# A change to a kernel

A Trainium2 kernel in raw Bass. Each change is traced through the code before it is run; then its result is given, and at the end why.

## The inputs

From the reference program:

~~~python
D_MODEL = 1024
BATCH = 1
SEQ = 256
DEPTH = 1
HEAD_DIM = 64
N_MOBA_HEADS = 6
N_DIL_HEADS = 6
N_MEM_HEADS = 4
N_MEM = 256
MOBA_BLOCK = 256
MOBA_TOPK = 3
MOBA_QCHUNK = 128
DIL_PATTERNS = ((128, 1), (512, 4), (2048, 16))
DIL_BLOCK = 128
D_FF = 2816
CONV_WIDTH = 3
ROPE_THETA = 10000.0
EPS = 1e-6
N_BRANCHES = 3
MOBA_W = N_MOBA_HEADS * HEAD_DIM
DIL_W = N_DIL_HEADS * HEAD_DIM
MEM_W = N_MEM_HEADS * HEAD_DIM
IN_COLS = 3 * MOBA_W + 3 * DIL_W + MEM_W + N_BRANCHES * D_MODEL
DEPTH_2 = 2
D_MIX = D_MODEL
ATT_HEADS = 8
ATT_HD = 64
D_ATT = ATT_HEADS * ATT_HD
D_CONV = 256
CONV_GROUPS = 4
CONV_K = 31
D_RNN = 256
RNN_BLOCKS = 4
RNN_BD = D_RNN // RNN_BLOCKS
RNN_CONV_K = 4
RG_C = 8.0
Q_BLOCK = 128
Q0, Q1 = 0, D_ATT
K0, K1 = Q1, Q1 + D_ATT
V0, V1 = K1, K1 + D_ATT
F0, F1 = V1, V1 + ATT_HEADS
C0, C1 = F1, F1 + 2 * D_CONV
R0, R1 = C1, C1 + D_RNN
G0, G1 = R1, R1 + D_RNN
N_IN = G1
PEER_HEADS = 8
N_KEYS = 128
N_EXPERTS = N_KEYS * N_KEYS
D_KEY = 256
TOPK = 16
def setup_inputs(seed=0):
    out = dict(first_inputs(seed))
    for name, value in second_inputs(seed + 1).items():
        if name != "x":
            out[name + "_2"] = value
    return out
def setup_inputs(seed=0):
    import zlib
    import numpy as np
    out = dict(_drawn_inputs(seed))
    spreads = {}
    factors = {'mix_norm_g': 4.765,
     'mem_norm_g': 8.0,
     'moba_q_norm_g': 8.0,
     'moba_k_norm_g': 8.0,
     'dil_q_norm_g': 8.0,
     'dil_k_norm_g': 8.0,
     'mem_q_norm_g': 8.0,
     'mem_k_norm_g': 8.0,
     'ffn_norm_g': 2.737,
     'ffn_conv_b': 4.315,
     'norm1_g_2': 5.037,
     'conv_dw_b_2': 32.623,
     'conv_ln_g_2': 53.928,
     'conv_ln_b_2': 58.96,
     'rg_conv_b_2': 3.269,
     'rg_b_r_2': 39.494,
     'rg_b_i_2': 34.232,
     'norm2_g_2': 39.928,
     'final_g_2': 35.173}
    for name, (base, spread) in spreads.items():
        noise = np.random.default_rng([zlib.crc32(name.encode()), seed]).standard_normal(out[name].shape)
        drawn = base * np.exp(spread * noise) if base else spread * noise
        out[name] = __import__('jax').numpy.asarray(drawn.astype(out[name].dtype))
    for name, factor in factors.items():
        out[name] = (out[name] * factor).astype(out[name].dtype)
    return out
~~~

## The kernel

This version passes the check below. Parts that the changes do not touch are left out, as marked.

~~~python
from contextlib import ExitStack
import numpy as np
import concourse.bass as bass
from concourse import mybir
ALU = mybir.AluOpType
ACT = mybir.ActivationFunctionType
AX = mybir.AxisListType.X
F32 = mybir.dt.float32
I32 = mybir.dt.int32
U32 = mybir.dt.uint32
P = 128
EPS = 1e-6
# ... lines 13 to 20 left out
NRING, NLATE = 6, 3
# ... lines 22 to 29 left out
HEADS = ((0, 12), (12, 24), (24, None))
B_HEAD, B_N2, B_FIN, B_END = 0, 384, 384 + 2048, 384 + 3072
S_QKV, S_GATE, S_MEM, S_BRANCH, S_OUT, S_UP, S_DOWN, S_MIX, S_END = 0, 10, 22, 24, 30, 34, 56, 67, 111
ORDER = [(0, 0), (0, 1), (1, 0), (1, 1)]
class Name:
    def __init__(self, key):
        self.key = key
# ... lines 37 to 46 left out
    def up(self, name, *key):
        if self.by_name:
            return self.name(name, *key)
        n = self.counts[name] = self.counts.get(name, 0) + 1
        assert self.values.setdefault((name, key), n) == n, (name, key)
        return self.sem(name), 1
    def at(self, name, *key):
        if self.by_name:
            return self.name(name, *key)
        return self.sem(name), self.values.get((name, key), 1)
# ... lines 57 to 59 left out
    def up(self):
        self.n += 1
        return self.sem, 1
    def now(self):
        return self.sem, self.n
# ... lines 65 to 67 left out
    def wait_ge(self, sem, value):
        if isinstance(sem, Name):
            self.eng.wait_ge(sem, value)
        elif self.seen.get(id(sem), 0) < value:
            self.eng.wait_ge(sem, value)
            self.seen[id(sem)] = value
# ... lines 74 to 90 left out
    def wait_ge(self, sem, value):
        if isinstance(sem, Name):
            self.way.append(("wait", sem.key))
        return self
    def then_inc(self, sem, value):
        if isinstance(sem, Name):
            self.way.append(("signal", sem.key))
        return self
    def matmul(self, out, lhsT, rhs, **k):
        return self.run(max(0.24, 0.03 + 0.00176 * wide(rhs)) * (0.75 if lhsT.shape[0] <= 64 else 1.0))
    def transpose(self, out, src, ident):
        return self.run(0.16)
    def activation(self, out, src, func, **k):
        own = func not in (ACT.Copy, ACT.Identity, ACT.Square)
        return self.run(0.22 + 0.00073 * wide(src) + 0.19 * ("accum_out" in k), (ACT.Exp if func == ACT.Tanh else func) if own else None)
# ... lines 106 to 117 left out
        self.bank, self.S, self.T, self.O = order, S, T, O
        self.scr, self.hT, self.tmp = scr, hT, tmp
# ... lines 120 to 145 left out
def program(nc, T, out):
    ctx = ExitStack()
    with ctx:
# ... lines 149 to 151 left out
        up, at = sig.up, sig.at
# ... lines 153 to 169 left out
        scr = sb("scr", 2816)
        keep = sb("keep", 2630)
        mixs = sb("mixs", 1024)
        tmp = sb("tmp", 3072)
        junk = sb("junk", 1024)
# ... lines 175 to 181 left out
        def bank(i):
            return psum[:, 512 * i:512 * i + 512]
# ... lines 184 to 194 left out
        kk4 = kk[:, :].rearrange("p (a h n) -> p a h n", a=2, h=8)
# ... lines 196 to 206 left out
        row_y = [osb[:, 1024 * t:1024 * t + 1024] for t in range(2)]
        top = sm[:, 0:256].rearrange("p (a h k) -> p a h k", a=2, h=8)
        topi = smi[:, 0:256].rearrange("p (a h k) -> p a h k", a=2, h=8)
        topf = junk[:, 0:256].rearrange("p (a h k) -> p a h k", a=2, h=8)
        best = sm[:, 256:384].rearrange("p (h k) -> p h k", h=8)
        besti = smi[:, 256:384].rearrange("p (h k) -> p h k", h=8)
        hilo = smi[:, 384:512]
        hf = junk[:, 256:512].rearrange("p (a h k) -> p a h k", a=2, h=8)
# ... lines 215 to 222 left out
        def pair(i):
# ... lines 224 to 229 left out
            at_ = (less[0] + i - 7) % NRING
# ... lines 231 to 235 left out
        def four(b):
            return bank(b).rearrange("p (b t) -> p b t", b=4)
# ... lines 238 to 248 left out
        room = {
            "B0": Room(range(8), (0, 6), (2,), (4,), scr, hT, tmp),
            "M00": Room((0, 1, 2, 3, 0, 1, 2, 3), (0,), (2,), (3,), arena[:, 0:2816], arena[:, 3072:5120], arena[:, 5120:8192]),
            "B1": Room((4, 5, 6, 7, 4, 5, 6, 7), (4,), (6,), (7,), scr, hT, tmp),
        }
        for m in ("M01", "M10", "M11"):
            room[m] = Room((4, 5, 1, 3, 4, 5, 6, 7), (4, 6), (1,), (3,), scr, hT, tmp)
        BEFORE = {"B0": (None, None), "M00": (0, None), "B1": (0, None), "M01": (1, "M00"), "M10": (1, "M01"), "M11": (1, "M10")}
        def places(s, t):
            raw = room[s].scr[:, 0:1792]
            return [(0, 768, raw[:, 0:768]), (768, 384, v1[:, t, 0:384]), (1152, 768, raw[:, 768:1536]),
                    (1920, 384, v1[:, t, 384:768]), (2304, 256, raw[:, 1536:1792])]
        def pieces(s, t, c):
            for first, width, to in places(s, t):
                a0, a1 = max(first, 512 * c), min(first + width, 512 * c + 512)
                if a0 < a1:
                    yield to[:, a0 - first:a1 - first], slice(a0 - 512 * c, a1 - 512 * c)
        def segments(s, t):
            raw = room[s].scr
# ... lines 268 to 278 left out
        def qT1(s):
            return room[s].scr[:, 1792:2816].rearrange("p (b t) -> p b t", b=8)
        def hT_tile(s):
            return room[s].hT[:, 0:1024].rearrange("p (k t) -> p k t", k=8)
        def hT_edge(s):
            return room[s].hT[:, 0:1040].rearrange("p (k t) -> p k t", k=8)
# ... lines 285 to 295 left out
        def mixer_units(s, t):
            scr_, nk = room[s].scr, 128 * (t + 1)
            qT = scr_[:, 1024:1536].rearrange("p (b t) -> p b t", b=4)
            Lh = scr_[0:104, 1536:2048].rearrange("p (h t) -> p h t", h=4)
# ... lines 300 to 306 left out
            nk = u.nk
            s3 = psum[:, 512 * n:512 * n + 1024].rearrange("p (h k) -> p h k", h=2)[:, :, 0:nk]
            return (s3, sm_.rearrange("p (h k) -> p h k", h=2)[:, :, 0:nk], e_.rearrange("p (h k) -> p h k", h=2)[:, :, 0:nk])
# ... lines 310 to 315 stand in the diff
            return n in vector_pairs
        def diags_of(n):
            return diags(on_tensor.get(n, 0) % 4)
        plan, gathers, takes, consumed = {e: [] for e in ENGINES}, [], [], {}
        ways, paced = {}, {}
        def measure(stage, meter):
            found = {}
            for s in STAGES:
                found[s], r = [], None
                while r != "end":
# ... lines 326 to 328 left out
                    for key in list(consumed.values())[known:]:
                        last = [way for way in found[s] if ("signal", key) in way][-1]
                        last.append(("used", key))
            consumed.clear()
            return found
        def make_plan():
# ... lines 335 to 344 left out
                    us = [sum(w[1] for w in way if w[0] == "run") for way in ways[e][s]]
                    left_of[e, s] = [sum(us[i:]) for i in range(len(us) + 1)]
# ... lines 347 to 354 stand in the diff
                asleep.discard("DMA")
            def load_slabs():
# ... lines 357 to 378 left out
            def ready(keys):
                return max((seen[k] for k in keys), default=0.0) if all(k in seen for k in keys) else None
            def step_ready(e, s):
                keys = []
                for what, *arg in ways[e][s][at_step[e, s]]:
                    if what == "run":
                        break
                    if what == "wait":
                        keys.append(arg[0])
                    if what == "take":
                        load_slabs()
                        keys.append(("slab", taken[0]))
                return ready(keys)
            def late():
# ... lines 393 to 395 left out
                left = sum(left_of[e, s][at_step[e, s]] for s in (("B1", "M01"), ("M01", "Q01", "M10"), ("M10", "Q10", "M11"))[tile] for e in ENGINES)
                return (128 * tile + 128 - counts["dot"]) * T_PACE < left
            def wish(e, s, i):
                if s == "Q00":
                    tile = ORDER.index((int(s[1]), int(s[2])))
                    routed = sum(1 for hh in range(4) if ("routed", *ORDER[tile], hh) in seen)
                    return 0.9 if len(gathers) > 128 * tile + 32 * routed - T_AHEAD else 1.5
                if e == "PE" and s == "M00" and at_step["PE", "B1"] < T_HEAD:
                    return 1.3
                return 1 + 0.01 * i
            def choices(e, now):
                full = sum(1 for n in landed if landed[n] <= now)
                tight = full >= sum(1 for key in slots.values() if key in seen or key[0] == "taken") - T_KEEP
                first = 0 if tight and not late() else 2
# ... lines 410 to 416 left out
                if e == "DVE":
                    n = counts["dot"]
                    if n < len(gathers):
                        l, t = ORDER[n // 128]
                        yield ready([("landed", n), ("xn", l, t)]), first, ("dot", n)
                if e == "ACT":
                    n = counts["weigh"]
                    if n < len(gathers):
                        keys = [("dot", n), ("gated", *ORDER[n // 128], n % 128 // 32)]
                        yield ready(keys), first, ("weigh", n)
                if e in waiting and waiting[e]:
# ... lines 428 to 434 stand in the diff
                        keys = [("weight", n)] if kind == "down" else [("down_mm", n)]
                        yield ready(keys), first + 0.1 if kind == "down" else -1, (kind, n)
# ... lines 437 to 459 left out
                        way += [("wait", ("down_mm", m)) for m in tensor[-4:-3]]
# ... lines 461 to 555 left out
        def tensor_program(pe, measured=False):
            w = Waits(pe)
            bank_free = {i: None for i in range(8)}
            def wait_bank(b):
                if bank_free[b] is not None:
                    w.wait_ge(*bank_free[b])
# ... lines 562 to 590 left out
            def feature_tile(s, b, hT_, name, *key):
                for i in range(4):
                    if i % 2 == 0:
                        weights, n = take(s)
                        wk = blocks_of(weights, 8, 256)
                    if i == 0:
                        wait_bank(b)
                    for k in range(8):
                        ins = pe.matmul(bank(b)[:, 128 * i:128 * i + 128], wk[:, k, 128 * (i % 2):128 * (i % 2) + 128], hT_[:, k, :],
                                        start=(k == 0), stop=(k == 7))
                    if i == 1:
                        ins.then_inc(*up("half", name, *key))
                        consumed[n] = ("half", name, *key)
                    if i == 3:
                        ins.then_inc(*up(name, *key))
                        consumed[n] = (name, *key)
                    yield 1
# ... lines 608 to 670 left out
            def begin(s):
# ... lines 672 to 674 left out
                if m is not None:
                    w.wait_ge(*at("gated", int(m[1]), int(m[2]), 3))
                    w.wait_ge(*at("qp", m, 3))
            def block(t):
                s = "B%d" % t
                r = room[s]
                b_, scr_, hTt, hTe = r.bank, r.scr, hT_tile(s), hT_edge(s)
# ... lines 682 to 735 left out
                yield from turn_tile(s, scr_[:, 0:1024], b_[6:8], "turned_a", at("att_out", s, 2), "o")
                for br, (kb, k0) in enumerate(((3, 0), (3, 3), (2, 6))):
                    if t:
                        for h in range(2):
                            yield from token_tile(s, b_[h], hTt, "gates", t, 2 * br + h)
                            bank_free[b_[h]] = at("gates_out", t, 2 * br + h)
                    for h in range(2):
# ... lines 743 to 753 left out
                        bank_free[b] = at("branch_out", t, br, h)
                        yield
                yield from turn_tile(s, scr_[:, 0:1024], b_[6:8], "turned_a", at("merged", t, 1), "m")
                w.wait_ge(*at("turned_a", s, "m", 1))
                for c in range(2):
                    yield from token_tile(s, b_[c], hTt, "wout", s, c)
                    bank_free[b_[c]] = at("wout_x", s, c)
# ... lines 761 to 763 left out
                yield from turn_tile(s, scr_[:, 1024:2048], b_[6:8], "turned_v", at("scaled", s, "f"), "f")
                w.wait_ge(*at("turned_v", s, "f", 1))
                for f in range(22):
# ... lines 767 to 778 left out
                    bank_free[b] = at("ffn_conv", t, f, 1)
# ... lines 780 to 794 left out
                for h in range(2):
                    bank_free[b_[6 + h]] = at("ffn_x", t, h)
            def first_gates():
                b_, hTt = room["B0"].bank, hT_tile("B0")
                w.wait_ge(*at("turned_v", "B0", "h", 1))
                for c in range(6):
                    after = at("gates_out", 0, c - 2) if c > 1 else at("mem_out", 1, 1) if c else at("turned_v", "B0", "h", 1)
                    yield from token_tile("G0", (b_[5], b_[3])[c % 2], hTt, "gates", 0, c, after=after)
# ... lines 803 to 812 stand in the diff
                yield
                yield from turn_tile(s, scr_[:, 0:1024], b_[6:8], "turned_v", at("scaled", s, "h"), "h")
                w.wait_ge(*at("turned_v", s, "h", 1))
                b = b_[0]
                yield from feature_tile(s, b, hTt, "conv_in", s)
                bank_free[b] = at("ypad", s)
                b = b_[1]
                yield from feature_tile(s, b, hTt, "rnn_in", s)
                bank_free[b] = at("xpad", s)
# ... lines 822 to 824 left out
                for k in range(8):
                    ins = pe.matmul(bank(b)[0:104, 0:128], wf3[:, k, :], hTt[:, k, :], start=(k == 0), stop=(k == 7))
                ins.then_inc(*up("forget", s))
                bank_free[b] = at("forget_out", s)
                yield
                yield from feature_tile(s, b_[0], hTt, "q", s)
                bank_free[b_[0]] = at("q_out", s)
                yield from feature_tile(s, b_[1], hTt, "k", s)
                bank_free[b_[1]] = at("k_out", s)
# ... lines 834 to 842 left out
                bank_free[b] = at("ln_var", s)
                yield
                yield from token_tile(s, b_[2], hTt, "v", s)
                bank_free[b_[2]] = at("v_out", s)
# ... lines 847 to 852 left out
                for i in range(4):
                    ins = pe.transpose(bank(b)[:, 128 * i:128 * i + 128], scr_[:, 128 * i:128 * i + 128], ident)
                ins.then_inc(*up("o_turn", s))
                bank_free[b] = at("o_out", s)
# ... lines 857 to 860 left out
                for c in range(2):
                    b = b_[6 + c]
                    yield from token_tile(s, b, mixT, "wout", s, c)
                    bank_free[b] = at("wout_x", s, c)
                    yield
                yield
                yield
# ... lines 868 to 889 stand in the diff
                w.wait_ge(*at("rnn_ri", s, 3))
                w.wait_ge(*at("yc", s, 1))
# ... lines 892 to 901 left out
            def down(n):
# ... lines 903 to 912 left out
                if k == 127:
                    for h in range(2):
                        bank_free[ADD[h]] = at("peer_x", n // 128, h)
# ... lines 916 to 930 left out
        def scalar_program(act, measured=False):
# ... lines 932 to 946 left out
            def turn_tile(s, key, banks, dst):
                for h in range(2):
                    if dst is not None:
                        w.wait_ge(*at("turn", s, key, h))
                        act.activation(dst[:, 4 * h:4 * h + 4, :], four(banks[h]), ACT.Copy).then_inc(*up("turned_a", s, key, h))
                    yield
                yield
            def attention(s, t, units, *free):
                r = room[s]
                for i in range(len(units) + 2):
# ... lines 957 to 973 left out
                    if 1 <= i <= len(units):
# ... lines 975 to 979 left out
                        act.activation(r.tmps[4 + j % 2][:, 0:256 * nb], bank(r.T[j % len(r.T)])[:, 0:256 * nb],
                                       ACT.Copy).then_inc(*up("att_p", s, j))
# ... lines 982 to 984 left out
            def begin(s):
                t, m = BEFORE[s]
                if t is not None:
# ... lines 988 to 994 stand in the diff
                    w.wait_ge(*at("angle", a))
                    act.activation(ang[:, a], ang[:, a], ACT.Sin).then_inc(*up("sine", a))
            def block(t):
                s = "B%d" % t
                r = room[s]
                b_, scr_, hTt = r.bank, r.scr, hT_tile(s)
                begin(s)
                yield from rms_tile(s, scr_[:, 0:1024], "h", (sig.sem("l_x%d" % t), 16))
# ... lines 1003 to 1007 left out
                def head_roots(g):
                    first, last = HEADS[g][0], HEADS[g][1] or (36 if t == 0 else 28)
                    root(s, "heads%d" % g, sm[:, 920 + first:920 + last])
                for c in range(5):
# ... lines 1012 to 1022 left out
                    for i, (d, of) in enumerate(pieces(s, t, c)):
                        act.activation(d, bank(b_[c % 2])[:, of], ACT.Copy, scale=sm[:, 641 + 3 * t:642 + 3 * t]).then_inc(*up("qkv_out", t, c, i))
# ... lines 1025 to 1028 left out
                if t == 0:
                    for u in range(2):
                        yield from turn_tile(s, "m%d" % u, b_[6:8], None)
                    for u in range(2):
# ... lines 1033 to 1035 left out
                        act.activation(mem_k[:, u, :], b[:, 0:256], ACT.Copy, scale=sm[:, 10 + u:11 + u]).then_inc(*up("mem_out", u, 0))
                        act.activation(v1[:, u, 768:1024], b[:, 256:512], ACT.Copy, scale=sm[:, 10 + u:11 + u]).then_inc(*up("mem_out", u, 1))
                        yield
                def heads():
                    head_roots(2)
                    yield
                    for i, (blocks, dst) in enumerate(query_key_groups(s, t)):
                        n = len(blocks)
                        w.wait_ge(*at("qk_turn", t, i))
                        act.activation(dst, bank(b_[i % 2])[:, 0:128 * n].rearrange("p (b t) -> p b t", b=n),
                                       ACT.Copy).then_inc(*up("qk_out", t, i))
                        yield
                    if t == 0:
                        w.wait_ge(*at("qk_turn", t, 4))
                        act.activation(k1T[:, 6:8, :].rearrange("p b t -> p (b t)"), bank(b_[0]), ACT.Copy).then_inc(*up("qk_out", t, 4))
# ... lines 1051 to 1090 left out
            def first_gates():
                b_ = room["B0"].bank
# ... lines 1093 to 1098 left out
            def mixer(l, t):
# ... lines 1100 to 1102 left out
                r = room[s]
                b_, scr_, tmp_, hTt = r.bank, r.scr, r.tmp, hT_tile(s)
                qT = scr_[:, 1024:1536].rearrange("p (b t) -> p b t", b=4)
                fa, fe = scr_[0:104, 2176:2304], scr_[0:104, 2304:2432]
                mixT = r.hT[:, 1024:2048].rearrange("p (k t) -> p k t", k=8)
                qp = tmp_[:, 0:2048].rearrange("p (b t) -> p b t", b=16)
                begin(s)
                yield from rms_tile(s, scr_[:, 0:1024], "h", at("ffn_x", t, 1) if l == 0 else at("peer_x", t, 1))
# ... lines 1111 to 1125 left out
                act.activation(qT, four(b_[0]), ACT.Copy).then_inc(*up("q_out", s))
                yield
                w.wait_ge(*at("k", s))
                act.activation(kT[:, :, tok], four(b_[1]), ACT.Copy).then_inc(*up("k_out", s))
                yield
                w.wait_ge(*at("v", s))
                act.activation(v23[:, t, :], bank(b_[2]), ACT.Copy).then_inc(*up("v_out", s))
# ... lines 1133 to 1135 left out
                act.activation(mixT[:, 0:4, :], four(b_[0]), ACT.Copy).then_inc(*up("o_out", s))
# ... lines 1137 to 1142 left out
                yield from rms_tile(s, row_y[t], "x", *before)
                yield
                yield from turn_tile(s, "x", b_[6:8], hTt)
                for c in range(4):
                    for _ in range(4):
# ... lines 1148 to 1154 stand in the diff
                yield from route(l, t, 0)
            def route(l, t, hh):
                s = "M%d%d" % (l, t)
                gt = gate[t][:, 32 * hh:32 * hh + 32]
                w.wait_ge(*at("gate_diff", s, hh))
                act.activation(gt, gt, ACT.Exp).then_inc(*up("gate_exp", s, hh))
                yield
            def rest(l, t):
                for hh in range(1, 4):
                    yield from route(l, t, hh)
            def recurrence(l, t):
                s = "M%d%d" % (l, t)
                lv = V_L + L_END * l
                nl, ii, aa, tt = (row_y[t][:, 256 * i:256 * i + 256] for i in range(4))
# ... lines 1169 to 1173 left out
                for g in range(2):
                    for bl in range(2):
                        c = lv + (L_BR, L_BI)[g] + bl
                        cols_ = slice(256 * g + 128 * bl, 256 * g + 128 * bl + 128)
                        act.activation(row_y[t][:, cols_], bank(room[s].bank[3])[:, cols_], ACT.Sigmoid,
# ... lines 1179 to 1186 left out
            def convolution(l, t):
                s = "M%d%d" % (l, t)
                lv = V_L + L_END * l
                mixT = room[s].hT[:, 1024:2048].rearrange("p (k t) -> p k t", k=8)
                root(s, "ln", junk[:, 256:384])
# ... lines 1192 to 1197 left out
            def weigh(n):
# ... lines 1199 to 1204 left out
                act.activation(wn, wn, ACT.Copy, scale=gate[t][:, k:k + 1]).then_inc(*up("weight", n))
# ... lines 1206 to 1211 left out
                act.activation(diags_of(n), ident, ACT.Copy, scale=wn).then_inc(*up("diag", n))
            def finish(t):
                s = "F%d" % t
                yield from rms_tile(s, row_y[t], "y", at("peer_x", 2 + t, 1), at("dot", 256 + 128 * t + 127))
# ... lines 1216 to 1228 left out
        def vector_program(v, measured=False):
            w = Waits(v)
            own = Steps(sig.sem("v_step"))
# ... lines 1232 to 1253 left out
            def turn_tile(s, key, gain, banks, dst):
                for h in range(2):
                    if gain is not None:
                        g_ = gain[:, 4 * h:4 * h + 4].unsqueeze(2).to_broadcast([P, 4, 128])
                        w.wait_ge(*at("turn", s, key, h))
                        w.wait_ge(sig.sem("l_v"), 16)
                        v.tensor_tensor(dst[:, 4 * h:4 * h + 4, :], four(banks[h]), g_, ALU.mult).then_inc(*up("turned_v", s, key, h))
                    yield
                yield
            def attention(s, t, units, out):
                r = room[s]
                for i in range(len(units) + 2):
# ... lines 1266 to 1295 left out
                    if i >= 2 and units[i - 2].last:
# ... lines 1297 to 1308 left out
                        v.tensor_tensor(y3, o3, dd.unsqueeze(2).to_broadcast([P, n, 64]), ALU.mult).then_inc(*up("att_out", s, u.n))
                    if i >= 2:
                        yield
            def begin(s):
                t, m = BEFORE[s]
                if t is not None:
# ... lines 1315 to 1321 stand in the diff
                w.wait_ge(*own.now())
                v.reciprocal(z, z).then_inc(*own.up())
                w.wait_ge(*own.now())
# ... lines 1325 to 1334 left out
            def rotary():
                ang = junk[:, 0:128].rearrange("p (a t f) -> p a t f", a=2, t=2)
                kf = junk[:, 128:256].rearrange("p (a t f) -> p a t f", a=2, t=2)
# ... lines 1338 to 1370 left out
            def block(t):
                s = "B%d" % t
                r = room[s]
                b_, scr_, hTt, hTe = r.bank, r.scr, hT_tile(s), hT_edge(s)
                merged, xs2 = scr_[:, 0:1024], scr_[:, 1024:2048]
                act = scr_[:, 0:2816].rearrange("p (f t) -> p f t", f=22)
# ... lines 1377 to 1379 left out
                yield from turn_tile(s, "h", vecs[:, V_MIX:V_MIX + 8], b_[6:8], hTt)
                segs = segments(s, t)
                nh = 36 if t == 0 else 28
                sq = [r.tmp[:, 384 * i:384 * i + 384] for i in range(8)]
                squared = {}
                def sums(g, *after):
                    first, last = HEADS[g][0], HEADS[g][1] or nh
                    hs, hy, ht = (sm[:, 880 + 40 * i + first:880 + 40 * i + last] for i in range(3))
                    for i, (u, v3, n, place, gain) in enumerate(segs):
# ... lines 1389 to 1397 left out
                        v.tensor_reduce(hs[:, place - first:place - first + n], q3, AX, ALU.add).then_inc(*own.up())
# ... lines 1399 to 1404 left out
                def norms(g):
                    first, last = HEADS[g][0], HEADS[g][1] or nh
# ... lines 1407 to 1456 left out
                def heads():
# ... lines 1458 to 1462 left out
                    yield from attention(s, t, block_units(s, t), scr_)
# ... lines 1464 to 1506 left out
                for f in range(22):
                    b, u = bank(b_[f % 4]), r.tmp[:, 256 * (f % 4):256 * (f % 4) + 256]
# ... lines 1509 to 1524 left out
                w.wait_ge(*at("ffn_down", t, 10))
                for h in range(2):
# ... lines 1527 to 1535 stand in the diff
                    for _, _, src in found:
                        rr_.append(rests[turns[0] % 4][:, 0:src.shape[-1]])
                        turns[0] += 1
                    firsts = []
                    for val, _, src in found:
                        v.max(val[:, 0:8], src).then_inc(*own.up())
                        firsts.append(own.now())
                    for (val, idx, src), done in zip(found, firsts):
                        w.wait_ge(*done)
                        v.max_index(idx[:, 0:8], val[:, 0:8], src).then_inc(*own.up())
                    w.wait_ge(*own.now())
                    for i, ((val, _, src), rest) in enumerate(zip(found, rr_)):
                        v.match_replace(rest, val[:, 0:8], src, -3e38).then_inc(*up(name, *key, i))
                    firsts = []
                    for i, ((val, _, src), rest) in enumerate(zip(found, rr_)):
                        w.wait_ge(*at(name, *key, i))
                        v.max(val[:, 8:16], rest).then_inc(*own.up())
                        firsts.append(own.now())
                    for (val, idx, src), rest, done in zip(found, rr_, firsts):
                        w.wait_ge(*done)
# ... lines 1556 to 1589 stand in the diff
                    yield
                    w.wait_ge(*own.now())
                    v.tensor_tensor(oh, oh, topf[:, a, hs_].unsqueeze(2).to_broadcast([P, 2, 16, 16]), ALU.mult).then_inc(*own.up())
                    yield
                    w.wait_ge(*own.now())
# ... lines 1595 to 1601 stand in the diff
                v.tensor_tensor(eidx[:, cols_], e1, e2, ALU.add).then_inc(*up("routed", l, t, hh))
                gt = gate[t][:, 32 * hh:32 * hh + 32]
                g3 = gt.rearrange("p (h k) -> p h k", h=2)
                gs = sm[:, 720 + 2 * hh:722 + 2 * hh]
                v.tensor_tensor(g3, best[:, hs_], best[:, hs_, 0:1].to_broadcast([P, 2, 16]), ALU.subtract).then_inc(*up("gate_diff", s, hh))
                yield
                w.wait_ge(*at("gate_exp", s, hh))
# ... lines 1609 to 1612 left out
                v.tensor_tensor(g3, g3, gs.unsqueeze(2).to_broadcast([P, 2, 16]), ALU.mult).then_inc(*up("gated", l, t, hh))
                yield
            def rest(l, t):
                w.wait_ge(*at("gated", l, t, 0))
                for hh in range(1, 4):
                    yield from route(l, t, hh)
            def mixer(l, t):
# ... lines 1620 to 1623 left out
                r = room[s]
                b_, scr_, tmp_, hTt = r.bank, r.scr, r.tmp, hT_tile(s)
                xs = scr_[:, 0:1024]
                Lh = scr_[0:104, 1536:2048].rearrange("p (h t) -> p h t", h=4)
                fz, fa, fe, f1, f2, f3 = (scr_[0:104, 2048 + 128 * i:2176 + 128 * i] for i in range(6))
# ... lines 1629 to 1634 left out
                yield from turn_tile(s, "h", vecs[:, V_N1 + 8 * l:V_N1 + 8 * l + 8], b_[6:8], hTt)
# ... lines 1636 to 1682 left out
                v.scalar_tensor_tensor(fz, fz, 0.0, f3, ALU.min, ALU.subtract).then_inc(*own.up())
# ... lines 1684 to 1696 left out
                yield from attention(s, t, mixer_units(s, t), scr_)
# ... lines 1698 to 1704 left out
                xn = row_y[t]
# ... lines 1706 to 1710 left out
                yield from turn_tile(s, "x", None, b_[6:8], None)
                for _ in range(16):
                    yield 1
# ... lines 1714 to 1720 stand in the diff
                i, c = slot_of.get(n, 0), 128 * t + k
                w.wait_ge(sig.sem("row%d" % i), landed_at.get(n, 16))
                w.wait_ge(*at("xn", l, t))
                row = pair(i)[:, 0:1024]
                v.tensor_tensor_reduce(out=row, in0=row, in1=row_y[t], scale=1.0, scalar=0.0, op0=ALU.mult, op1=ALU.add,
                                       accum_out=hid[:, c:c + 1]).then_inc(*up("dot", n))
            def down(n):
# ... lines 1728 to 1730 left out
                if last[0] // 128 == n // 128:
                    w.wait_ge(*at("accumulate", last[0]))
                v.scalar_tensor_tensor(x3[:, t, :], pair(slot_of.get(n, 0))[:, 1024:2048], wexp[:, c:c + 1], x3[:, t, :], ALU.mult,
                                       ALU.add).then_inc(*up("accumulate", n))
                last[0] = n
            def close(n):
                t = ORDER[n // 128][1]
                w.wait_ge(*at("down_mm", n))
                if last[0] // 128 == n // 128:
                    w.wait_ge(*at("accumulate", last[0]))
                for h in range(2):
                    add_to_x(t, h, ADD[h], "peer_x", n // 128, h)
            def recurrence(l, t):
                s = "M%d%d" % (l, t)
                l0, l1, l2, l3, l4 = (sm[:, 700 + 2 * i:702 + 2 * i] for i in range(5))
                nl, ii, aa, tt = (row_y[t][:, 256 * i:256 * i + 256] for i in range(4))
                dd = junk[:, 768:1024]
                mixT = room[s].hT[:, 1024:2048].rearrange("p (k t) -> p k t", k=8)
# ... lines 1749 to 1781 left out
            def convolution(l, t):
# ... lines 1783 to 1803 left out
                b = bank(room[s].bank[3])[:, 0:128]
                mean, var, rr, r2 = (junk[:, 128 * i:128 * i + 128] for i in range(4))
                sq3 = junk[:, 512:768]
# ... lines 1807 to 1809 left out
                v.tensor_tensor(b2(yc), b2(yc), mean.unsqueeze(1).to_broadcast([P, 2, 128]), ALU.subtract).then_inc(*own.up())
# ... lines 1811 to 1820 left out
                v.tensor_tensor(b2(yc), b2(yc), rr.unsqueeze(1).to_broadcast([P, 2, 128]), ALU.mult).then_inc(*up("ln_out", s))
                yield
            def finish(t):
                s, y = "F%d" % t, row_y[t]
# ... lines 1825 to 1829 left out
            last = [-1]
# ... lines 1831 to 1846 left out
        def gather_program(pool):
            w = Waits(pool)
            held = {}
            for n, i in gathers:
                (l, t), k = ORDER[n // 128], n % 128
# ... lines 1852 to 1859 stand in the diff
                    w.wait_ge(*at(*consumed.get(less[0] - NRING + i - 7, ("ffn_down", 1, 10))))
                w.wait_ge(*at("routed", l, t, k // 32))
# ... lines 1862 to 1866 left out
        def load_program(sp):
            w = Waits(sp)
            count = [0]
            def slab(i, width=SLOT):
                n = count[0]
                count[0] += 1
                if n >= NRING:
                    w.wait_ge(*at(*consumed.get(before(n), ("ffn_down", 1, 10))))
# ... lines 1875 to 1881 stand in the diff
                sp.dma_start(rgw[:, :], T["rgw"][l]).then_inc(sig.sem("l_rg"), 16)
                if l:
                    w.wait_ge(*at("forget", "M01"))
# ... lines 1885 to 1888 left out
            x_in = T["x"].rearrange("(t p) d -> p t d", p=P)
            def block(t):
# ... lines 1891 to 1894 left out
                for c in range(10):
                    slab(S_QKV + c)
                    if t == 0 and c == 3:
# ... lines 1898 to 1900 left out
                        sp.dma_start(mem3, T["mem"].rearrange("(t p) d -> p t d", p=P)).then_inc(sig.sem("l_m"), 16)
# ... lines 1902 to 1949 left out
            for t in range(2):
                w.wait_ge(*at("y", t))
                sp.dma_start(o3[:, t, :], row_y[t]).then_inc(sig.sem("l_out"), 16)
# ... lines 1953 to 1991 left out
    for at, m in ((K_MC, np.where(causal, 0.0, NEG)), (K_MD, np.where(counts > 0, 0.0, NEG)), (K_CD, counts)):
# ... lines 1993 to 1997 left out
        at = 64 * (h % 2) + h
        c[at + 32, K_SEL + h // 2] = 8.0
        c[at, K_SEL + 5 + h // 2] = 1.0
    for at in (0, 64):
# ... lines 2002 to 2004 left out
def kernel(**inputs):
# ... lines 2006 to 2016 left out
        for at in (0, 32, 64, 96):
# ... lines 2018 to 2032 left out
    keys = np.stack([a["peer_k1_2"], a["peer_k2_2"]], axis=1).transpose(0, 4, 1, 2, 3).reshape(2, P, 2048)
# ... lines 2034 to 2054 left out
    up = a["w_ffn_up"][0]
# ... lines 2056 to 2086 left out
~~~

## The check

Each version is built for the chip and then run in the instruction-level simulator with its race detector on. The run must end, and the outputs must be finite and agree with the reference within bounds. A version can fail by a data race, a semaphore race, a deadlock, NaN or inf, wrong values, a read of memory that it has not written, or a refusal by the build. The simulator fills memory that was never written with NaN and refuses most reads of bytes that still belong to an earlier tile. The race detector takes semaphore waits and drains, with what follows from them, as order. Queue order serves between TensorE's matmuls and transposes, except in the row-tile case below; on another engine it does not order a compute instruction's write after an earlier compute instruction's read, whatever the distance. It also counts as data races, when nothing orders them, two engines on one PSUM bank and 32-partition quadrant, reads included; two matmuls from different row tiles of one tiling mode into one bank and quadrant; and two Pool instructions in which different Q7 cores both read or both write the same 16 partitions, the cores being counted from each operand's start partition. A wait on an engine's compute instruction covers its earlier compute instructions. Most reads of SBUF or PSUM bytes last written under another tensor's name are refused, padding included.

## Change 1, to the kernel above

~~~diff
--- before.py
+++ after.py
@@ -310,6 +310,9 @@
         def tops_of(t, i):
             mx = sm[:, 864 + 8 * t:872 + 8 * t].rearrange("p (a h) -> p a h", a=4)
             return mx[:, i % 2, :], mx[:, 2 + i % 2, :]
+        def key_bank(s, hh):
+            return room[s].bank[(0, 2, 1, 3)[hh]]
+        ARENA_FREE = (("wq", "M00", 0), ("wq", "M00", 3), ("key_scores", "M00", 3), ("key_scores", "M00", 3))
         tables = T["peer"]
         vector_pairs, on_tensor = set(), {}
         def on_vector(n):
@@ -347,8 +350,8 @@
             def signal(key, when):
                 seen[key] = when + T_HOP
                 asleep.clear()
-                if key == ("key_scores", "M00", 1, 1):
-                    for i in range(4):
+                for i in range(4):
+                    if key == ARENA_FREE[i]:
                         seen["free", i] = when + T_HOP
             def request(queue, n, when, mb):
                 queues[queue].append([n, when, mb])
@@ -428,7 +431,7 @@
                     n = waiting[e][0]
                     if e == "PE":
                         keys = [("diag", n)] + [("peer_x", n // 128 - 1, h) for h in range(2) if n >= 128 and n % 128 == 0]
-                        keys += [("top_rest", "M00", 1, a, 1) for a in range(2) if n == 0]
+                        keys += [("top_rest", "M00", hh, 1, 1) for hh in range(2) if n == 0]
                         yield ready(keys), first + 0.1, ("down", n)
                     else:
                         kind, n = n
@@ -803,10 +806,9 @@
             def mixer(l, t):
                 s = "M%d%d" % (l, t)
                 r = room[s]
-                b_, scr_, tmp_ = r.bank, r.scr, r.tmp
+                b_, scr_ = r.bank, r.scr
                 hTt = hT_tile(s)
                 mixT = r.hT[:, 1024:2048].rearrange("p (k t) -> p k t", k=8)
-                qp = tmp_[:, 0:2048].rearrange("p (b t) -> p b t", b=16)
                 begin(s)
                 yield
                 yield
@@ -868,22 +870,26 @@
                 yield
                 yield from turn_tile(s, row_y[t], b_[6:8], "turned_a", at("xn", l, t), "x")
                 w.wait_ge(*at("turned_a", s, "x", 1))
-                for c in range(4):
-                    yield from feature_tile(s, b_[c], hTt, "wq", s, c)
-                    bank_free[b_[c]] = at("qp", s, c)
-                yield
+                for c in range(5):
+                    if c < 4:
+                        b = b_[(1, 3)[c % 2]]
+                        yield from feature_tile(s, b, hTt, "wq", s, c)
+                        bank_free[b] = at("qp", s, c)
+                    if c:
+                        yield from key_scores(s, c - 1)
+            def key_scores(s, hh):
+                l, b = int(s[1]), key_bank(s, hh)
+                qp = room[s].tmp[:, 0:2048].rearrange("p (b t) -> p b t", b=16)
                 w.wait_ge(sig.sem("l_kk"), 16 * (l + 1))
-                w.wait_ge(*at("qp", s, 3))
-                for hh in range(2):
-                    for a in range(2):
-                        b = b_[2 * a + hh]
-                        wait_bank(b)
-                        for h in range(4):
-                            ins = pe.matmul(bank(b)[:, 128 * h:128 * h + 128], qp[:, 2 * (4 * hh + h) + a, :], kk4[:, a, 4 * hh + h, :],
-                                            start=True, stop=True)
-                        ins.then_inc(*up("key_scores", s, hh, a))
-                        bank_free[b] = at("top_rest", s, 2 * hh + 1, a, 1)
-                        yield
+                w.wait_ge(*at("qp", s, hh))
+                wait_bank(b)
+                for a in range(2):
+                    for h in range(2):
+                        ins = pe.matmul(bank(b)[:, 256 * a + 128 * h:256 * a + 128 * h + 128], qp[:, 2 * (2 * hh + h) + a, :],
+                                        kk4[:, a, 2 * hh + h, :], start=True, stop=True)
+                ins.then_inc(*up("key_scores", s, hh))
+                bank_free[b] = at("top_rest", s, hh, 1, 1)
+                yield
             def convolution(l, t):
                 s = "M%d%d" % (l, t)
                 sums, sq3 = bank(room[s].bank[3])[:, 0:128], junk[:, 512:768]
@@ -988,7 +994,7 @@
                     w.wait_ge(*at("ffn_x", t, 1))
                 if m is not None:
                     w.wait_ge(*at("gated", int(m[1]), int(m[2]), 3))
-                    w.wait_ge(*at("key_scores", m, 1, 1))
+                    w.wait_ge(*at("key_scores", m, 3))
             def rotary():
                 ang = junk[:, 0:128].rearrange("p (a t f) -> p a t f", a=2, t=2)
                 for a in range(2):
@@ -1148,7 +1154,7 @@
                         yield
                     w.wait_ge(*at("wq", s, c))
                     w.wait_ge(*at("att_out", s, 0))
-                    act.activation(qp[:, 4 * c:4 * c + 4, :], four(b_[c]), ACT.Copy).then_inc(*up("qp", s, c))
+                    act.activation(qp[:, 4 * c:4 * c + 4, :], four(b_[(1, 3)[c % 2]]), ACT.Copy).then_inc(*up("qp", s, c))
                 yield
                 for _ in range(4):
                     yield
@@ -1315,7 +1321,7 @@
                     w.wait_ge(*at("ffn_down", t, 10))
                     w.wait_ge(*at("ffn_x", t, 1))
                 if m is not None:
-                    w.wait_ge(*at("key_scores", m, 1, 1))
+                    w.wait_ge(*at("key_scores", m, 3))
                     w.wait_ge(*at("qp", m, 3))
             def log1p(e_, z, z2, p_):
                 v.tensor_scalar(z, e_, 2.0, None, ALU.add).then_inc(*own.up())
@@ -1527,9 +1533,9 @@
                     add_to_x(t, h, b_[6 + h], "ffn_x", t, h)
             def route(l, t, hh):
                 s = "M%d%d" % (l, t)
-                b_ = room[s].bank
-                spare, cand = (mixs, row_y[1]) if s == "M00" else (room[s].tmp[:, 1024:2048], room[s].tmp[:, 2048:3072])
-                rests = [spare[:, 256 * i:256 * i + 256] for i in range(4)]
+                b = bank(key_bank(s, hh))
+                cand = row_y[1] if s == "M00" else room[s].tmp[:, 2048:3072]
+                rests = [mixs[:, 256 * i:256 * i + 256] for i in range(4)]
                 turns = [0]
                 def top16(found, name, *key):
                     rr_ = []
@@ -1556,34 +1562,50 @@
                         v.max_index(idx[:, 8:16], val[:, 8:16], rest).then_inc(*own.up())
                 hs_ = slice(2 * hh, 2 * hh + 2)
                 cand_ = cand[:, 512 * (hh % 2):512 * (hh % 2) + 512]
-                c4 = cand_.rearrange("p (h i j) -> p h i j", h=2, i=16)
+                c3 = cand_.rearrange("p (h n) -> p h n", h=2)
                 oh = cand_.rearrange("p (h k j) -> p h k j", h=2, k=16)
+                w.wait_ge(*at("key_scores", s, hh))
                 for a in range(2):
-                    c = 256 * (hh % 2)
-                    b = bank(b_[2 * a + hh // 2])
-                    top16([(top[:, a, 2 * hh + i, :], topi[:, a, 2 * hh + i, :], b[:, c + 128 * i:c + 128 * i + 128])
+                    top16([(top[:, a, 2 * hh + i, :], topi[:, a, 2 * hh + i, :], b[:, 256 * a + 128 * i:256 * a + 128 * i + 128])
                            for i in range(2)], "top_rest", s, hh, a)
                     yield
                     yield
                 w.wait_ge(*own.now())
                 v.tensor_copy(topf[:, :, hs_, :], topi[:, :, hs_, :]).then_inc(*own.up())
-                v.tensor_tensor(c4, top[:, 0, hs_].unsqueeze(3).to_broadcast([P, 2, 16, 16]),
-                                top[:, 1, hs_].unsqueeze(2).to_broadcast([P, 2, 16, 16]), ALU.add).then_inc(*own.up())
-                yield
-                w.wait_ge(*own.now())
-                top16([(best[:, 2 * hh + i, :], besti[:, 2 * hh + i, :], cand_[:, 256 * i:256 * i + 256]) for i in range(2)],
+                for first, last, n, at_ in ((0, 3, 16, 0), (3, 16, 4, 48)):
+                    m = last - first
+                    v.tensor_tensor(c3[:, :, at_:at_ + m * n].rearrange("p h (i j) -> p h i j", i=m),
+                                    top[:, 0, hs_, first:last].unsqueeze(3).to_broadcast([P, 2, m, n]),
+                                    top[:, 1, hs_, 0:n].unsqueeze(2).to_broadcast([P, 2, m, n]), ALU.add).then_inc(*own.up())
+                yield
+                w.wait_ge(*own.now())
+                top16([(best[:, 2 * hh + i, :], besti[:, 2 * hh + i, :], cand_[:, 256 * i:256 * i + 100]) for i in range(2)],
                       "best_rest", s, hh)
                 yield
                 yield
                 bi, hl = smi[:, 256 + 32 * hh:288 + 32 * hh], hilo[:, 32 * hh:32 * hh + 32]
+                hi, lo = (hf[:, a, hs_].rearrange("p h k -> p (h k)") for a in range(2))
+                w.wait_ge(*own.now())
+                v.tensor_scalar(hl, bi, 4, None, ALU.logical_shift_right).then_inc(*own.up())
+                w.wait_ge(*own.now())
+                v.tensor_copy(lo, hl).then_inc(*own.up())
+                w.wait_ge(*own.now())
+                v.tensor_scalar(hl, bi, 2, None, ALU.logical_shift_right).then_inc(*own.up())
+                w.wait_ge(*own.now())
+                v.tensor_copy(hi, hl).then_inc(*own.up())
+                w.wait_ge(*own.now())
+                v.scalar_tensor_tensor(hi, hi, -9.0, lo, ALU.add, ALU.max).then_inc(*own.up())
+                yield
+                e1, e2 = (junk[:, 512 + 128 * a + 32 * hh:544 + 128 * a + 32 * hh] for a in range(2))
+                w.wait_ge(*own.now())
+                v.tensor_scalar(e1, hi, 4.0, 36.0, ALU.mult, ALU.add).then_inc(*own.up())
+                w.wait_ge(*own.now())
+                v.scalar_tensor_tensor(e1, hi, 16.0, e1, ALU.mult, ALU.min).then_inc(*own.up())
+                w.wait_ge(*own.now())
+                v.tensor_copy(lo, bi).then_inc(*own.up())
+                w.wait_ge(*own.now())
+                v.tensor_tensor(lo, lo, e1, ALU.subtract).then_inc(*own.up())
                 for a in range(2):
-                    w.wait_ge(*own.now())
-                    if a == 0:
-                        v.tensor_scalar(hl, bi, 4, None, ALU.logical_shift_right).then_inc(*own.up())
-                    else:
-                        v.tensor_scalar(hl, bi, 15, None, ALU.bitwise_and).then_inc(*own.up())
-                    w.wait_ge(*own.now())
-                    v.tensor_copy(hf[:, a, hs_].rearrange("p h k -> p (h k)"), hl).then_inc(*own.up())
                     w.wait_ge(*own.now())
                     v.tensor_tensor(oh, hf[:, a, hs_].unsqueeze(3).to_broadcast([P, 2, 16, 16]),
                                     iota.unsqueeze(1).unsqueeze(1).to_broadcast([P, 2, 16, 16]), ALU.is_equal).then_inc(*own.up())
@@ -1595,7 +1617,6 @@
                     v.tensor_reduce(ef[:, a, hs_], oh, AX, ALU.add).then_inc(*up("expert", s, hh, a))
                     yield
                     w.wait_ge(*at("expert", s, hh, a))
-                e1, e2 = (junk[:, 512 + 128 * a + 32 * hh:544 + 128 * a + 32 * hh] for a in range(2))
                 cols_ = slice(128 * t + 32 * hh, 128 * t + 32 * hh + 32)
                 v.tensor_scalar(e1, e1, 128.0, float(16384 * l), ALU.mult, ALU.add).then_inc(*own.up())
                 w.wait_ge(*own.now())
@@ -1714,7 +1735,6 @@
                 yield
                 for _ in range(4):
                     yield
-                w.wait_ge(*at("key_scores", s, 1, 1))
                 yield from route(l, t, 0)
             def dot(n):
                 (l, t), k = ORDER[n // 128], n % 128
@@ -1852,8 +1872,7 @@
                 if i in held:
                     w.wait_ge(*at("accumulate" if on_vector(held[i]) else "down_mm", held[i]))
                 elif i < 4:
-                    w.wait_ge(*at("key_scores", "M00", 1, 1))
-                    w.wait_ge(*at("qp", "M00", 3))
+                    w.wait_ge(*at(*ARENA_FREE[i]))
                 elif i < 7:
                     w.wait_ge(*at("att_over", 1))
                 else:
@@ -1875,7 +1894,7 @@
                 sp.dma_start(slot(n)[:, 0:width], T["slabs"][i][:, 0:width]).then_inc(sig.sem("slab%d" % place(n)), 16)
             def small(l):
                 if l:
-                    w.wait_ge(*at("key_scores", "M01", 1, 1))
+                    w.wait_ge(*at("key_scores", "M01", 3))
                 sp.dma_start(kk[:, :], T["keys"][l]).then_inc(sig.sem("l_kk"), 16)
                 if l:
                     w.wait_ge(*at("rnn_gates", "M01"))
~~~

### Trace

1. The hunks in order.
 - `key_bank` picks room banks (0, 2, 1, 3). `ARENA_FREE` names one key per gather slot 0 to 3.
 - The planner's `signal` and the key of down 0 follow the new names.
 - PE `mixer`: wq tiles go to `b_[1]`/`b_[3]` in turn, interleaved with a new `key_scores(s, hh)`.
 - Both `begin`s and `small` wait on `("key_scores", m, 3)`.
 - ACT reads wq from `b_[(1, 3)[c % 2]]`.
 - `route`: rests always lie in `mixs`. There are 100 candidates per head instead of 256, and new index arithmetic in `hf`, `hilo` and `junk`.
 - The DVE mixer loses its wait on all scores, and the Pool waits use `ARENA_FREE`.

2. PE banks in M00, where `b_` is (0,1,2,3,0,1,2,3). wq0 goes to bank 1 and wq1 to bank 3, then scores 0 go to bank 0. wq2 goes to bank 1, and `wait_bank` asks for qp 0. Scores 1 go to bank 2. wq3 goes to bank 3 after qp 1. Scores 2 go to bank 1, whose free entry is qp 2, and scores 3 go to bank 3 after qp 3. Can a score tile overwrite a wq tile that ACT still reads? `bank_free[b] = at("qp", s, c)` and `w.wait_ge(*at("qp", s, hh))` both stand before the matmuls, so no.

3. In M01, M10 and M11 `b_` starts (4,5,1,3). The wq banks are 5 and 3, and the score banks are 4, 1, 5, 3. The same waits apply. ACT reads `b_[(1, 3)[c % 2]]`, matching PE for c = 0 to 3.

4. Layout inside a score bank. For a = 0, 1 and h = 0, 1 the columns are 256a + 128h to +128, ending at 512. The Vector reads `b[:, 256 * a + 128 * i : +128]` for head 2hh+i, and PE used `qp[:, 2 * (2 * hh + h) + a]` and `kk4[:, a, 2 * hh + h]`. For hh=3, a=1, h=1 that is block 15, head 7. qp c=3 writes blocks 12 to 15, and hh=3 needs exactly those. Each matmul has `start=True` on its own columns and accumulates nothing, so cleared written-bits do no harm.

5. Score bank release. `bank_free[b] = at("top_rest", s, hh, 1, 1)` is the `match_replace` of a=1, i=1. The last read of the bank is this one: the later `max` and `max_index` read `rest`, and earlier Vector reads are covered. One `key_scores` increment follows all four matmuls, and `route` waits for it before the first `v.max`. PE and Vector never share a bank there.

6. Down 0 formerly needed top_rest of hh=1 for banks 0 and 2. Those banks now hold hh=0 and hh=1. The planner keys `("top_rest", "M00", hh, 1, 1)` for hh 0 and 1 match. `ADD` and the waits inside `down` are left out, and nothing printed contradicts banks 0 and 2 being tracked through `bank_free`.

7. Is a gather allowed into live arena bytes? M00 has scr at 0:2816, hT at 3072:5120 and tmp at 5120:8192. The body of `pair` is left out; four 2048-wide slots fit 8192.
 - Slot 0 is scr 0:2048. wq 0 follows `turned_a` "x", which follows xn, so all use of scr by PE, ACT and DVE is over.
 - Slot 1 holds the rest of scr and hT 0:1024. wq 3 is the last reader of hTt.
 - Slot 2 holds mixT and qp blocks 0 to 7. Slot 3 holds qp blocks 8 to 15 and the tail of tmp. Scores 3 is the last reader of qp, and it waited for qp 3, so ACT's writes are covered.
 - M00's cand is `row_y[1]` and its rests are in `mixs`, outside the arena.

8. Moving rests. Routing hh=0 can now run while qp blocks 8 to 15 (tmp 1024:2048) are still being written, so `mixs` must serve in the other rooms too. Could a mixer's data be alive in `mixs`? Its uses are left out. In M00 the passing code already overwrote it at this point, and M01 followed. Mixer products flow through mixT, wout and xn before routing starts, and ACT and PE `begin` of the next stage wait for `gated` 3. cand stays at tmp 2048:3072, which qp does not reach.

9. Rests rotation: a=0 uses 0 and 1, a=1 uses 2 and 3, best uses 0 and 1 again. Before reuse, `w.wait_ge(*own.now())` covers the last `max_index` read of 0 and 1. The order of a write after a read holds, also at the next route, where `turns` restarts at 0.

10. Candidates. A pair (i, j) can be in the top 16 only if (i+1)(j+1) ≤ 16: i=1 gives j<8, i=2 gives j<5, i=3 gives j<4, and later i fewer. Kept are 3·16 = 48 and 13·4 = 52, together 100. The slices 0:48 and 48:100 are disjoint and both are written. `top16` reads `256 * i` to +100, all written, after a wait covering both adds.

11. Decoding: i = max((b>>2) − 9, b>>4).
 - b=0: max(−9, 0) = 0.
 - b=40: max(1, 2) = 2. b=47: max(2, 2) = 2.
 - b=48: max(3, 3) = 3. b=64: max(7, 4) = 7. b=99: max(15, 6) = 15.
 The start is min(16i, 4i+36): i=2 gives 32, i=3 gives 48, i=7 gives 64, i=15 gives 96. Hence b=47 gives j=15, b=64 gives j=0 and b=99 gives j=3. All are small integers, exact in fp32, as the Trainium skill page on VectorE says of values below 2^24.

12. Hazards in the chain. `hl` is written, copied to `lo`, waited for, rewritten and copied to `hi`. Each step has `w.wait_ge(*own.now())` before it, so reads after writes and writes after reads are both ordered. The temporary e1 at junk 512+32hh is consumed by the subtraction before the next `yield`. Later writes near it (the `ef` reduction, whose definition is left out) come after waits. The one-hot `oh` overwrites cand after a wait covering its last reads.

13. Removed wait in the DVE mixer: `route` now waits per hh. The first reads of PSUM by hh=0 need only scores 0. `topi`, `best` and `hf` columns are per hh. PE never waits on Vector routing in order to produce scores 1 to 3 of the same tile, so no cycle forms. Scores 0 and 1 need only banks freed before xn.

14. Semaphores: wq and key_scores are incremented by PE alone, in issue order, with per-key values, so the new waits read well-defined counts. The reload of `kk` waits for M01's scores 3, the last reader of layer 0's keys.

15. Weighing. No fault was found. The riskiest new access is the early gather into slot 0 or 1 of the arena, closed by wq 0 and wq 3 coming after `turned_a` "x" and, for slot 1, after the last hTt read. The next is `mixs` in the later rooms, which rests partly on left-out lines. The forecast is a pass.

Verdict before the run: it passes the check (chance of passing: 83 in 100).

### Result

The version passed the check.

## Why change 1 passed

A near version failed with a data race:

~~~text
RaceCondition: Single-core race (core 0)
WRITE(tmp) without proper synchronization with prior op READ(tmp) which is DVE instruction #1373, but this WRITE is only synchronized with DVE instructions through #1363.
Prior Instruction I-6856 : DVE MaxIndex wait:S[v_step]>=693 out=[dt.uint32@smi_set+8:[[512, 128], [1, 8]]] in=[dt.float32@sm_set+8:[[1024, 128], [1, 8]], dt.float32@tmp_set+1024:[[3072, 128], [1, 128]]]  update:S[v_step]++1
Current Instruction I-1747 : ACT Activation wait:S[wq]>=7 out=[dt.float32@tmp_set+1024:[[3072, 128], [1, 512]]] in=[dt.float32@psum_set+2560:[[4096, 128], [1, 512]], 0, 1, 0] func=ActivationFunctionType.Copy  update:S[qp]++1
~~~

From that version to this one:

~~~diff
--- before.py
+++ after.py
@@ -1535,6 +1535,6 @@
                 s = "M%d%d" % (l, t)
                 b = bank(key_bank(s, hh))
-                spare, cand = (mixs, row_y[1]) if s == "M00" else (room[s].tmp[:, 1024:2048], room[s].tmp[:, 2048:3072])
-                rests = [spare[:, 256 * i:256 * i + 256] for i in range(4)]
+                cand = row_y[1] if s == "M00" else room[s].tmp[:, 2048:3072]
+                rests = [mixs[:, 256 * i:256 * i + 256] for i in range(4)]
                 turns = [0]
                 def top16(found, name, *key):
~~~

The easiest place to break was the scratch space of the first top-16 search. `key_scores(s, c - 1)` now runs between the wq tiles, and the DVE mixer's wait on all scores is gone. So `route(l, t, 0)` can search while ACT is still writing `qp` blocks 8 to 15, which lie at `tmp` 1024:2048. The kernel stays right because `rests = [mixs[:, 256 * i:256 * i + 256] for i in range(4)]` keeps the search out of `tmp`, and `cand` lies at 2048:3072, past `qp`.

The near version took `spare` from `room[s].tmp[:, 1024:2048]`. Its message names both sides. The MaxIndex writes `smi_set+8` and reads `tmp_set+1024`, 128 wide: the second index search of a=0, head 0, in `rests[0]`. The Activation waits for `wq>=7`, which is four tiles of M00 plus three of M01, so c=2. It copies `psum_set+2560`, bank 5, to `tmp` 1024:1536.

Its `wq` wait and its `att_out` wait do not cover that later DVE read. The rule comes from the message and the stated check: a write needs a semaphore order after an earlier read by another engine. Before the change, all four `qp` copies preceded every score, and routing waited for those scores, so the same `spare` was safe.

On a chip. No chip run of this version is shown, and a pass in the simulator leaves that open.

The trace in hindsight. The forecast was right. Step 8 decided it: it names routing of hh=0 beside the `qp` writes at "tmp 1024:2048" and gives `mixs` as what keeps them apart.

Step 13 is false in "Scores 0 and 1 need only banks freed before xn". In M00 scores 1 use `b_[2]`, bank 2, which is also `b_[6]`; the "x" turn fills it after xn. PE's wait on `turned_a` "x" 1 covers its release, so the finding that there is no cycle stands.

Steps 6, 7, 8 and 12 leaned on left-out lines: `ADD`, the body of `pair`, other uses of `mixs`, and `ef`. The pass settles these for the simulator: no race or wrong value came from `mixs` in the later rooms or from the earlier arena gathers.

To carry over. When a change lets a consumer start before all pieces of a producer's buffer are written, check whether the consumer's scratch space aliases the pieces still to come, since the old wait on everything may have been its only protection.
